# A change to a kernel

A Trainium2 kernel in Tile. Each change is traced through the code before it is run; then its result is given, and at the end why.

## The inputs

From the reference program:

~~~python
D_MODEL = 1024
BATCH = 1
SEQ = 256
DEPTH = 2
HEAD_DIM = 64
A_HEADS = 8
A_KV = 2
B_HEADS = 8
B_KV = 2
C_HEADS = 16
D_FF = 2816
GRID_W = 64
Q_BLOCK = 128
WINDOW = 128
NA_KH = 8
NA_KW = 16
ROPE_THETA = 10000.0
EPS = 1e-6
EVEN_IN = (A_HEADS + 2 * A_KV + B_HEADS + 2 * B_KV) * HEAD_DIM
EVEN_OUT = (A_HEADS + B_HEADS) * HEAD_DIM
ODD_IN = 3 * C_HEADS * HEAD_DIM
ODD_OUT = C_HEADS * HEAD_DIM
NEG_INF = -1e30
DEPTH_2 = 1
N_ATTN_HEADS = 8
ATTN_HEAD_DIM = 64
ATTN_WIDTH = N_ATTN_HEADS * ATTN_HEAD_DIM
N_REC_HEADS = 4
REC_HEAD_DIM = 128
REC_WIDTH = N_REC_HEADS * REC_HEAD_DIM
D_MIX = ATTN_WIDTH + REC_WIDTH
IN_COLS = 3 * ATTN_WIDTH + N_ATTN_HEADS + 4 * REC_WIDTH
CONV_WIDTH = 3
FOX_BLOCK = 128
HGRN_CHUNK = 64
LN_EPS = 1e-5
RMS_EPS = 1e-6
DEEPNORM_ALPHA = (2.0 * DEPTH_2) ** 0.25
DEEPNORM_BETA = (8.0 * DEPTH_2) ** -0.25
_drawn_inputs = setup_inputs
def setup_inputs(seed=0):
    out = dict(first_inputs(seed))
    for name, value in second_inputs(seed + 1).items():
        if name != "x":
            out[name + "_2"] = value
    return out
def setup_inputs(seed=0):
    import zlib
    import numpy as np
    out = dict(_drawn_inputs(seed))
    spreads = {}
    factors = {'a_q_norm': 6.509,
     'a_k_norm': 7.196,
     'b_sink': 8.0,
     'c_rel_bias': 3.087,
     'fox_f_bias_2': 4.666,
     'fox_norm_g_2': 3.433,
     'hgrn_norm_g_2': 6.089,
     'ln_mix_b_2': 2.846,
     'conv_b_2': 8.0,
     'ln_ffn_b_2': 2.737}
    for name, (base, spread) in spreads.items():
        noise = np.random.default_rng([zlib.crc32(name.encode()), seed]).standard_normal(out[name].shape)
        drawn = base * np.exp(spread * noise) if base else spread * noise
        out[name] = __import__('jax').numpy.asarray(drawn.astype(out[name].dtype))
    for name, factor in factors.items():
        out[name] = (out[name] * factor).astype(out[name].dtype)
    return out
~~~

## The kernel

This version passes the check below. Parts that the changes do not touch are left out, as marked.

~~~python
from contextlib import ExitStack
import numpy as np
import concourse.bass as bass
import concourse.tile as tile
from concourse import mybir
from concourse.masks import make_identity
F32 = mybir.dt.float32
F32R = mybir.dt.float32r
AF = mybir.ActivationFunctionType
ALU = mybir.AluOpType
AX = mybir.AxisListType
P = 128
T = 256
D = 1024
DFF = 2816
KD = D // P
KF = DFF // P
BLK = 1024
NSLOT = 22
LOOK = 6
NWB = 5
NRAW = 5
NC1 = 14
NC2 = 7
WARM = 18
NDEF = 6
DEF_STEPS = [0, 0, 0, 1, 1, 1, 0, None, 1] + [i for i in range(2, NDEF) for _ in range(4)]
ORD = ["q0", "va", "q1", "k2", "q2", "k3", "q3", "sg"]
COLS = ["ffn1_norm0", "mix_norm0", "ffn2_norm0", "ffn1_norm1", "mix_norm1", "ffn2_norm1",
        "final_norm", "ln_emb_g", "ln_emb_b", "fox_g", "hgrn_g", "ln_mix_g", "ln_mix_b",
        "conv0", "conv1", "conv2", "convb"]
COLW = [8] * 9 + [4, 4, 8, 8] + [44] * 4
COLO = {n: int(sum(COLW[:i])) for i, n in enumerate(COLS)}
NCOL = int(sum(COLW))
def _wt(w, c0):
    return w[:, c0:c0 + P].reshape(KD, P, P).transpose(1, 0, 2).reshape(1, P, BLK)
def _ws(w):
    n = w.shape[1]
    assert n == 512
    k = w.shape[0] // P
    return w.reshape(k // 2, 2, P, n).transpose(0, 2, 1, 3).reshape(k // 2, P, BLK)
def _wd(w):
    k, m = w.shape[0] // P, w.shape[1] // P
    t = w.reshape(k, P, m, P).transpose(2, 0, 1, 3).reshape(m * k // 8, 8, P, P)
    return t.transpose(0, 2, 1, 3).reshape(m * k // 8, P, BLK)
def _wo(w):
    h = w.shape[0] // 2
    return np.concatenate([_wd(w[:h]), _wd(w[h:])])
def _ffn_blocks(wg, wu, wd):
    out = []
    for i in range(KF):
        out += [_wt(wg, i * P), _wt(wu, i * P)]
    out.append(_wd(wd))
    return np.concatenate(out)
def stage_blocks(stage, a):
# ... lines 56 to 72 left out
    if stage == "mix2":
# ... lines 74 to 79 left out
        for d in ORD:
            if len(d) == 2 and d[1].isdigit():
                out.append(_wt(w, (qa if d[0] == "q" else ka) + int(d[1]) * P))
            else:
                c = {"va": va, "sg": gr}[d]
                out.append(_ws(w[:, c:c + 512]))
        wo = a["w_o_2"][0]
        return np.concatenate(out + [_wd(wo[:512, :768]), _wd(wo[512:, :768]), _wd(wo[:, 768:])])
    if stage == "ffn2":
        w, wd = a["w_up_2"][0], a["w_down_2"][0]
        out = []
        for i in range(KF):
            out += [_wt(w, i * P), _wt(w, DFF + i * P)]
        t = np.concatenate([wd[:, c:c + 256].reshape(KF, P, 256) for c in (512, 768)])
        t = t.reshape(KF // 2, 4, P, 256).transpose(0, 2, 1, 3).reshape(KF // 2, P, BLK)
        return np.concatenate(out + [_ws(wd[:, :512]), t])
    raise KeyError(stage)
HORD = [0, 4, 1, 5, 2, 6, 3, 7]
ON_POOL = {"mix1": (0, 32, 4)}
STAGE_NBLK = {"ffn10": 66, "ffn20": 66, "ffn11": 66, "ffn21": 66, "mix0": 20, "mix1": 32, "mix2": 36, "ffn2": 66}
def _rope_tables():
    f = np.float32
    def cs(pos, dim):
        inv = (f(10000.0) ** (-np.arange(0, dim, 2, dtype=f) / f(dim))).astype(f)
        ang = (pos.astype(f)[:, None] * inv[None, :]).astype(f)
        return np.cos(ang).astype(f), np.sin(ang).astype(f)
# ... lines 106 to 115 left out
def _band_mask():
    q, k = np.arange(T)[:, None], np.arange(T)[None, :]
    m = np.where(np.abs(q - k) <= 128, 0.0, -1e30).astype(np.float32)
    return np.ascontiguousarray(m.reshape(2, P, T).transpose(1, 0, 2)).reshape(P, 512)
def mix0_inputs(a):
    sw = np.concatenate([np.arange(16, 32), np.arange(16), np.arange(48, 64), np.arange(32, 48)])
    g = [a["a_q_norm"][0], a["a_q_norm"][0][sw], a["a_k_norm"][0], a["a_k_norm"][0][sw]]
    g = np.concatenate(g + [a["b_sink"][0][HORD]])
    return {"m0tab": np.concatenate([_rope_tables(), _band_mask()], 1),
            "m0row": np.ascontiguousarray(np.broadcast_to(g, (P, g.size)))}
def col_inputs(a):
    c = lambda v: v.reshape(-1, P).T
    return np.ascontiguousarray(np.concatenate([
        c(a["ffn1_norm"][0]), c(a["mix_norm"][0]), c(a["ffn2_norm"][0]),
        c(a["ffn1_norm"][1]), c(a["mix_norm"][1]), c(a["ffn2_norm"][1]),
        c(a["final_norm"]), c(a["ln_emb_g_2"]), c(a["ln_emb_b_2"]),
        c(a["fox_norm_g_2"][0]), c(a["hgrn_norm_g_2"][0]),
        c(a["ln_mix_g_2"][0]), c(a["ln_mix_b_2"][0]),
        c(a["conv_w_2"][0, 0]), c(a["conv_w_2"][0, 1]), c(a["conv_w_2"][0, 2]),
        c(a["conv_b_2"][0])], axis=1))
def mix1_inputs(a):
    q, k = np.arange(T)[:, None], np.arange(T)[None, :]
    cs = np.clip(q % 64 - 8, 0, 48)
    inside = (k % 64 >= cs) & (k % 64 < cs + 16)
    ri = k // 64 - q // 64 + 7
    ci = np.clip(k % 64 - q % 64 + 15, 0, 30)
    b = np.where(inside, a["c_rel_bias"][0][:, ri, ci], np.float32(-1e30)).reshape(KD, 2, 2, P, T)
    return {"m1bias": np.ascontiguousarray(b.transpose(0, 3, 1, 2, 4)).reshape(KD, P, BLK)}
LEVELS = [64, 32, 16, 8, 4, 2, 1]
# ... lines 145 to 160 left out
def ffn2_inputs(a):
    return {"f2g": np.ascontiguousarray(a["ln_ffn_g_2"].reshape(1, D)),
            "f2b": np.ascontiguousarray(a["ln_ffn_b_2"].reshape(1, D))}
def host_arrays(a, stages):
    w = np.concatenate([stage_blocks(s, a) for s in stages])
    x = a["x"].reshape(T, KD, P).transpose(2, 1, 0)
    return {"wst": w, "xT": np.ascontiguousarray(x), "cols": col_inputs(a), **mix0_inputs(a), **mix1_inputs(a),
            **mix2_inputs(a), **ffn2_inputs(a)}
class K:
    def __init__(self, tc, ctx, aps, stages):
        self.tc, self.nc, self.aps, self.ctx = tc, tc.nc, aps, ctx
        pool = lambda n, b, **k: ctx.enter_context(tc.tile_pool(name=n, bufs=b, **k))
        self.cp = pool("const", 1)
        self.wp = pool("wp", 1)
# ... lines 175 to 180 left out
        self.raw, self.ready = {}, {}
        self.start = {s: sum(STAGE_NBLK[r] for r in stages[:i]) for i, s in enumerate(stages)}
        self.next_unit = self.next_prep = self.cur = 0
        self.n6 = 5
        self.look, self.behind = LOOK, None
    def slot(self, name, dt=F32):
        t = self.sp.tile([P, BLK], dt, tag="slot", name=name, bufs=NSLOT)
        return t
    def tmp(self, tag, n, bufs=2, dt=F32):
        if n == T:
            return self.tp.tile([P, T], dt, tag="c1", name=tag, bufs=NC1)
        if n == 2 * T:
            return self.tp.tile([P, 2 * T], dt, tag="c2", name=tag, bufs=NC2)
        return self.tp.tile([P, n], dt, tag=tag, name=tag, bufs=bufs)
    def mm_ps(self):
        return self.pp.tile([P, 512], F32, tag="mm", name="mm", bufs=4)
    def six_ps(self):
        self.n6 = (self.n6 + 1) % 6
        return self.sc_ps() if self.n6 >= 4 else self.mm_ps()
    def sc_ps(self):
        return self.pp.tile([P, 512], F32, tag="sc", name="sc", bufs=2)
    def aux_ps(self):
        return self.pp.tile([P, 512], F32, tag="tr", name="aux", bufs=2)
    def load_unit(self, parts=1):
        if self.next_unit >= self.nblk:
            return
        u = self.next_unit
        self.next_unit += 1
        r = self.wp.tile([P, BLK], F32, tag="raw", name="raw", bufs=NRAW)
        n = BLK // parts
        for c in range(0, BLK, n):
            self.nc.sync.dma_start(out=r[:, c:c + n], in_=self.aps["wst"][u][:, c:c + n])
        self.raw[u] = r
    def load_part(self, i):
        if i == 0:
            self.raw[0] = self.wp.tile([P, BLK], F32, tag="raw", name="raw", bufs=NRAW)
            self.next_unit += 1
        c = slice(i * BLK // 2, (i + 1) * BLK // 2)
        self.nc.sync.dma_start(out=self.raw[0][:, c], in_=self.aps["wst"][0][:, c])
    def load_late(self, out, src):
        with self.tc.issue_after(self.first_norm.ins):
            self.nc.gpsimd.dma_start(out=out, in_=src)
    def on_pool(self, b):
        for s, (p0, p1, m) in ON_POOL.items():
            n = b - self.start[s]
            if p0 <= n < p1 and n % m == 0:
                return True
        return False
    def prep_parts(self, parts):
# ... lines 230 to 232 left out
        wh = self.wp.tile([P, BLK], F32R, tag="wh", name="wh", bufs=NWB)
        wl = self.wp.tile([P, BLK], F32R, tag="wl", name="wl", bufs=NWB)
# ... lines 235 to 242 left out
    def prep(self, parts=1):
# ... lines 244 to 248 left out
        wh = self.wp.tile([P, BLK], F32R, tag="wh", name="wh", bufs=NWB)
        wl = self.wp.tile([P, BLK], F32R, tag="wl", name="wl", bufs=NWB)
# ... lines 251 to 258 left out
    def block(self):
        b = self.cur
        self.cur += 1
        with ExitStack() as st:
            for i in self.behind or ():
                st.enter_context(self.tc.issue_after(i.ins))
            while self.next_prep < min(self.nblk, b + self.look):
                self.prep()
        return self.ready.pop(b)
    def mm2(self, ps, wh, wl, x2, first, last):
        mm = self.nc.tensor.matmul
        if first:
            mm(ps, wh, x2, start=True, stop=False)
        mm(ps[:, :T], wl, x2[:, :T], start=False, stop=False, skip_group_check=True)
        if not first:
            mm(ps, wh, x2, start=False, stop=last)
    def mm3(self, ps, wh, wl, xh, xl, first, last):
        mm = self.nc.tensor.matmul
        mm(ps, wh, xh, start=first, stop=False)
        mm(ps, wh, xl, start=False, stop=False)
        mm(ps, wl, xh, start=False, stop=last)
    def proj_t(self, ps):
        wh, wl = self.block()
        for k in range(KD):
            s = slice(k * P, (k + 1) * P)
            if ps.shape[1] == 2 * T:
                self.mm2(ps, wh[:, s], wl[:, s], self.x2(k), k == 0, k == KD - 1)
            else:
                self.mm3(ps, wh[:, s], wl[:, s], self.xh(k), self.xl(k), k == 0, k == KD - 1)
    def proj_n(self, ps, after=None):
        for kb in range(KD // 2):
            wh, wl = self.block()
            for kk in range(2):
                k = 2 * kb + kk
                c = slice(kk * 512, (kk + 1) * 512)
                for tt in range(2):
                    s = slice(tt * P, (tt + 1) * P)
                    xh, xl = self.xh(k)[:, s], self.xl(k)[:, s]
                    self.mm3n(ps[tt], xh, xl, wh[:, c], wl[:, c], k == 0, k == KD - 1)
            if kb == 0 and after is not None:
                after()
            yield
    def mm3n(self, ps, xh, xl, wh, wl, first, last):
        mm = self.nc.tensor.matmul
        mm(ps, xh, wh, start=first, stop=False)
        mm(ps, xh, wl, start=False, stop=False)
        mm(ps, xl, wh, start=False, stop=last)
    @staticmethod
    def hi(t, k):
        return t[k // 2][:, (k % 2) * 2 * T:(k % 2) * 2 * T + T]
    @staticmethod
    def lo(t, k):
        return t[k // 2][:, (k % 2) * 2 * T + T:(k % 2 + 1) * 2 * T]
    @staticmethod
    def both(t, k):
        return t[k // 2][:, (k % 2) * 2 * T:(k % 2 + 1) * 2 * T]
    def xh(self, k):
        return self.hi(self.xs, k)
    def xl(self, k):
        return self.lo(self.xs, k)
    def x2(self, k):
        return self.both(self.xs, k)
    def x(self, k):
        return self.xt[:, k * T:(k + 1) * T]
    def col(self, n, j):
        o = COLO[n] + j
        return self.cols[:, o:o + 1]
    def setup(self):
        nc = self.nc
        self.xt = self.cp.tile([P, KD * T], F32, name="xt")
        self.cols = self.cp.tile([P, NCOL], F32, name="cols")
        nc.scalar.dma_start(out=self.cols[:, :COLW[0]], in_=self.aps["cols"][:, :COLW[0]])
        nc.scalar.preload_act_table_set("natural_log_exp_and_others")
        self.ones = self.cp.tile([P, P], F32, name="ones")
# ... lines 333 to 346 left out
        self.ident = self.cp.tile([P, P], F32, name="ident")
        make_identity(nc, self.ident)
        self.eye = {1.0: self.ident}
        self.eps = self.cp.tile([P, 3], F32, name="eps")
# ... lines 351 to 353 left out
    def norm_begin(self):
        self.xs = [self.slot(f"xs{i}", F32R) for i in range(KD // 2)]
    def norm_tile(self, j, gain):
        self.norm_split(j, gain)
        self.norm_sum(j)
    def norm_split(self, j, gain):
        nc = self.nc
        g = self.col(gain, j)
        a = nc.scalar.activation(self.xh(j), self.x(j), AF.Copy, scale=g)
        v = nc.vector.scalar_tensor_tensor(out=self.xl(j), in0=self.x(j), scalar=g,
                                           in1=self.xh(j).bitcast(F32), op0=ALU.mult, op1=ALU.subtract)
        self.last_split = a, v
    def norm_sum_first(self):
        nc = self.nc
        for j in range(KD):
            sq = self.tmp("sq", T)
            with self.tc.issue_after(self.last_split[0].ins):
                nc.scalar.activation(sq, self.x(j), AF.Square)
            if j:
                acc = self.tmp("acc", T)
                with self.tc.issue_after(self.last_split[1].ins):
                    e = nc.gpsimd if j == KD - 1 else nc.vector
                    self.last_acc = e.tensor_tensor(out=acc, in0=sq, in1=self.acc, op=ALU.add)
                if j < KD - 1:
                    self.early = self.last_acc
                self.acc = acc
            else:
                self.acc = sq
        self.first_norm = self.last_acc
    def norm_sum(self, j):
        nc = self.nc
        sq = self.tmp("sq", T)
        nc.gpsimd.tensor_tensor(out=sq, in0=self.x(j), in1=self.x(j), op=ALU.mult)
        if j:
            acc = self.tmp("acc", T)
            self.last_acc = nc.gpsimd.tensor_tensor(out=acc, in0=sq, in1=self.acc, op=ALU.add)
            self.acc = acc
        else:
            self.acc = sq
    def stat_cols(self, maps):
        ps = self.aux_ps()
        n = len(maps)
        for tt in range(2):
            for i, a in enumerate(maps):
                self.nc.tensor.matmul(ps[:, tt * n + i:tt * n + i + 1], a[:, tt * P:(tt + 1) * P],
                                      self.ones[:, 0:1], start=True, stop=True)
        return ps[:, :2 * n]
    def rsqrt(self, ss, scale, out, eps=0):
        nc = self.nc
        n = out.shape[1]
        y, u, t = [self.tmp(f"nw{i}", 16, 3)[:, :n] for i in range(3)]
        nc.scalar.activation(u, ss, AF.Identity, scale=scale, bias=self.eps[:, eps:eps + 1])
        nc.scalar.activation(y, u, AF.Ln)
        nc.scalar.activation(y, y, AF.Exp, scale=-0.5)
        nc.gpsimd.tensor_tensor(out=t, in0=y, in1=y, op=ALU.mult)
        nc.gpsimd.tensor_tensor(out=t, in0=t, in1=u, op=ALU.mult)
        nc.gpsimd.tensor_scalar(out=t, in0=t, scalar1=-0.5, scalar2=1.5, op0=ALU.mult, op1=ALU.add)
        nc.gpsimd.tensor_tensor(out=out, in0=t, in1=y, op=ALU.mult)
        return out
    def bcast_in(self, cols, sign=(1.0,)):
        dg = self.tmp("dg", len(cols) * T)
        for i, c in enumerate(cols):
            for tt in range(2):
                o = i * T + tt * P
                self.nc.scalar.activation(dg[:, o:o + P], self.eye[sign[i]], AF.Copy, scale=c[:, tt:tt + 1])
        return dg
    def bcast_out(self, dg, name):
        n = dg.shape[1]
        ps = self.aux_ps()
        self.nc.tensor.matmul(ps[:, :n], self.ones, dg, start=True, stop=True)
        out = self.tmp(name, n)
        self.nc.scalar.activation(out, ps[:, :n], AF.Copy)
        return out
    def bcast(self, cols, name):
        return self.bcast_out(self.bcast_in(cols), name)
    def norm_end(self, bcast=True):
        ss = self.stat_cols([self.acc])
        self.rcol = self.rsqrt(ss, 1.0 / D, self.tmp("rc", 2, 2))
        if bcast:
            self.rb = self.bcast([self.rcol], "rb")
    def norm_bcast(self):
        nc = self.nc
        ps = self.aux_ps()[:, :T]
        nc.tensor.matmul(ps, self.ones, self.acc, start=True, stop=True)
        u, y, t = [self.tmp(f"nb{i}", T) for i in range(3)]
        nc.scalar.activation(u, ps, AF.Identity, scale=1.0 / D, bias=self.eps[:, 0:1])
        nc.scalar.activation(y, u, AF.Ln)
        nc.scalar.activation(y, y, AF.Exp, scale=-0.5)
        nc.vector.scalar_tensor_tensor(out=t, in0=y, scalar=-0.5, in1=y, op0=ALU.mult, op1=ALU.mult)
        nc.vector.tensor_tensor(out=t, in0=t, in1=u, op=ALU.mult)
        self.rb = self.tmp("rb", T)
        nc.vector.scalar_tensor_tensor(out=self.rb, in0=t, scalar=1.5, in1=y, op0=ALU.add, op1=ALU.mult)
    def ln_exp_tables(self):
        with self.tc.issue_after(self.last_act.ins):
            self.nc.scalar.preload_act_table_set("natural_log_exp_and_others")
    def ffn(self, next_gain, first=False):
        nc = self.nc
        h2 = [self.slot(f"h{i}", F32R) for i in range(KF // 2)]
        if not first:
            self.norm_bcast()
        for i in range(KF):
            pg = self.six_ps()
            if i == 0 and first:
                self.look = 2
                self.proj_t(pg)
                self.norm_sum_first()
                self.norm_bcast()
                self.look = LOOK
            else:
                self.proj_t(pg)
            pu = self.six_ps()
            self.proj_t(pu)
            s = self.tmp("s", T)
            self.fold(s, pg)
            nc.vector.tensor_tensor(out=s, in0=s, in1=self.rb, op=ALU.mult)
            sg = self.tmp("sg", T)
            self.last_act = nc.scalar.activation(sg, s, AF.Silu)
            hp = self.tmp("hp", T)
            self.fold(hp, pu)
            nc.vector.tensor_tensor(out=hp, in0=hp, in1=sg, op=ALU.mult)
            nc.scalar.activation(self.hi(h2, i), hp, AF.Copy)
            nc.vector.tensor_tensor(out=self.lo(h2, i), in0=hp, in1=self.hi(h2, i).bitcast(F32), op=ALU.subtract)
        self.ln_exp_tables()
        if next_gain is not None:
            self.norm_begin()
        n = 0
        for j in range(KD):
            ps = self.mm_ps()
            for k in range(KF):
                if n % 8 == 0:
                    wh, wl = self.block()
                s = slice((n % 8) * P, (n % 8 + 1) * P)
                n += 1
                self.mm2(ps, wh[:, s], wl[:, s], self.both(h2, k), k == 0, k == KF - 1)
            t = self.tmp("t", T)
            self.fold(t, ps)
            nc.vector.scalar_tensor_tensor(out=t, in0=t, scalar=0.5, in1=self.rb,
                                           op0=ALU.mult, op1=ALU.mult)
            nc.vector.tensor_tensor(out=self.x(j), in0=self.x(j), in1=t, op=ALU.add)
            if next_gain is not None:
                self.norm_tile(j, next_gain)
            else:
                self.trans_tile(j)
    def fold(self, out, ps):
        self.nc.scalar.activation(out, ps[:, T:], AF.Copy)
        self.nc.vector.tensor_tensor(out=out, in0=ps[:, :T], in1=out, op=ALU.add)
    def split_q(self, dst, src, scale):
        for h in range(2):
            own, other = slice(64 * h, 64 * h + 64), slice(64 - 64 * h, 128 - 64 * h)
            self.nc.scalar.activation(dst[own, h], src[own], AF.Copy, scale=scale)
            self.nc.vector.scalar_tensor_tensor(out=dst[other, h], in0=src[own], scalar=scale,
                                                in1=dst[own, h].bitcast(F32), op0=ALU.mult, op1=ALU.subtract)
    def split_k(self, dst, low, src):
        for h in range(2):
            own = slice(64 * h, 64 * h + 64)
            for i in range(2):
                self.nc.scalar.activation(dst[64 * i:64 * i + 64, h], src[own], AF.Copy)
            self.nc.vector.tensor_tensor(out=low[own, h], in0=src[own], in1=dst[own, h].bitcast(F32),
                                         op=ALU.subtract)
    def zero_others(self, t):
        for h in range(2):
            self.nc.gpsimd.memset(t[64 - 64 * h:128 - 64 * h, h].bitcast(F32), 0.0)
    def head_scores(self, q, k, low, h):
        ps = self.sc_ps().rearrange("p (a b) -> p a b", a=2)
        for qt in range(2):
            c = slice(qt * P, (qt + 1) * P)
            if low is None:
                self.nc.tensor.matmul(ps[:, qt], q[:, c], k[:, h], start=True, stop=True)
                continue
            self.nc.tensor.matmul(ps[:, qt], q[:, h, c], k[:, h], start=True, stop=False)
            self.nc.tensor.matmul(ps[:, qt], q[:, h, c], low[:, h], start=False, stop=True)
        return ps
    def head_exp(self, p, nm, den):
        for qt in range(2):
            self.nc.scalar.activation(p[:, qt], p[:, qt], AF.Exp, bias=nm[:, qt:qt + 1],
                                      accum_out=den[:, qt:qt + 1])
    def head_norm(self, p, den):
        nc = self.nc
        rd = self.tmp("rd", 2, 3)
        nc.vector.reciprocal(rd, den)
        for qt in range(2):
            e = nc.gpsimd if qt == 0 else nc.vector
            e.tensor_scalar(out=p[:, qt], in0=p[:, qt], scalar1=rd[:, qt:qt + 1], scalar2=None, op0=ALU.mult)
    def head_T(self, p):
        nc = self.nc
        ps = self.aux_ps().rearrange("p (a b) -> p a b", a=2)
        for qt in range(2):
            for kt in range(2):
                nc.tensor.transpose(ps[:, kt, qt * P:(qt + 1) * P], p[:, qt, kt * P:(kt + 1) * P], self.ident)
        pT = self.tmp("pT", 2 * T).rearrange("p (a b) -> p a b", a=2)
        nc.scalar.activation(pT, ps, AF.Copy)
        return pT
    def pair_pv(self, po, heads):
        for kt in range(2):
            for half, (v, pT) in enumerate(heads):
                self.nc.tensor.matmul(po[half * 64:half * 64 + 64, :T], v[kt], pT[:, kt],
                                      start=kt == 0, stop=kt == 1)
    def split_tile(self, dh, dl, src):
        self.nc.scalar.activation(dh, src, AF.Copy)
        self.nc.vector.tensor_tensor(out=dl, in0=src, in1=dh.bitcast(F32), op=ALU.subtract)
    def attention(self, heads, soft, oh, ol, done):
        n = len(heads)
        st = {}
        for i in range(n + 3):
# ... lines 558 to 567 left out
            j = i - 3
            if 0 <= j < n and st[j][3] == 1:
                po = self.mm_ps()
                t = st[j][2]
                self.pair_pv(po, [(st[o][1], st[o][4]) for o in (j - 1, j)])
                del st[j - 1], st[j]
                self.split_tile(oh(t), ol(t), po[:, :T])
                done.append(t)
            yield
    def mix0(self, next_gain):
# ... lines 578 to 580 left out
        row = self.ap_.tile([P, 264], F32, tag="m0row", name="m0row", bufs=1)
# ... lines 582 to 595 left out
        def proj(dst, after=None):
            ps = [self.mm_ps() for _ in range(2)]
            yield from self.proj_n(ps, after)
            for tt in range(2):
                nc.scalar.activation(dst[:, tt], ps[tt], AF.Copy, scale=self.rcol[:, tt:tt + 1])
# ... lines 601 to 614 left out
        def rot(src, dst, h, n, sub):
            for tt in range(2):
                C, S = gq[:, n, tt, 0], gq[:, n, tt, 1]
# ... lines 618 to 625 left out
                SS = S.rearrange("p (g s d) -> p g s d", g=g, s=2).unsqueeze(1).to_broadcast([P, h, g, 2, sub // 2])
# ... lines 627 to 630 left out
        def tr(src, c0):
            ps = self.aux_ps()[:, :T]
            for tt in range(2):
                nc.tensor.transpose(ps[:, tt * P:(tt + 1) * P], src[:, tt, c0:c0 + P], self.ident)
            return ps
# ... lines 636 to 643 left out
        kp = self.ap_.tile([P, 2, T], F32, tag="kp", name="kp", bufs=1)
        self.zero_others(kp)
        kl = self.ap_.tile([P, 2, T], F32R, tag="klo", name="kl", bufs=1)
# ... lines 647 to 649 left out
        def q_in(b):
            if b == 0:
                rq.append(rms(q[0], 8, "q", False))
                rot(q[0], qr[0], 8, 0, 32)
            else:
                rot(q[1], qr[1], 8, 2, 64)
        def k_in(b):
            if b == 0:
                rms(ka, 2, "k", True)
                rot(ka, kr[:, 0], 2, 1, 32)
            else:
                rot(kb, kr[:, 1], 2, 2, 64)
        def k_T(b):
            if b == FIRST:
                ps = tr(kr[:, b], 0)
                for h in range(2):
                    own = slice(64 * h, 64 * h + 64)
                    nc.scalar.activation(kp[own, h], ps[own], AF.Copy)
            else:
                self.split_k(kT, kl, tr(kr[:, b], 0))
        def q_T(b, t):
            if b == FIRST:
                nc.scalar.activation(qp[:, t], tr(qr[b], t * P), AF.Copy, scale=0.125)
            else:
                self.split_q(qT(b, t), tr(qr[b], t * P), 0.125)
        FIRST, SECOND = 1, 0
# ... lines 676 to 688 left out
        OH = lambda t: oh[t // 4][:, (t % 4) * T:(t % 4 + 1) * T]
        OL = lambda t: ol[t // 4][:, (t % 4) * T:(t % 4 + 1) * T]
        den, nm = [self.tmp(n, 32, 1).rearrange("p (g t h) -> p g t h", g=2, t=2) for n in ("gden", "gnm")]
        def soft_a(i, ps, p):
            mx = self.tmp("mx", 2, 3)
            r = rq[0][:, i:16:8]
            nc.vector.tensor_reduce(out=mx, in_=ps, axis=AX.X, op=ALU.max)
            nc.vector.scalar_tensor_tensor(out=nm[:, 0, :, i], in0=mx, scalar=-1.0, in1=r,
                                           op0=ALU.mult, op1=ALU.mult)
            return [r[:, 0:1], r[:, 1:2]]
        def soft_b(i, ps, p):
            mx = self.tmp("mx", 2, 3)
            for qt in range(2):
                nc.vector.tensor_tensor_reduce(out=p[:, qt], in0=ps[:, qt], in1=band[:, qt], scale=1.0,
                                               scalar=-3e38, op0=ALU.add, op1=ALU.max,
                                               accum_out=mx[:, qt:qt + 1])
            nc.vector.tensor_scalar(out=nm[:, 1, :, i], in0=mx, scalar1=-1.0, scalar2=nsink[:, i:i + 1],
                                    op0=ALU.mult, op1=ALU.min)
            return None
# ... lines 708 to 754 left out
        att = group(FIRST)
        self.look = 1
        for _ in proj(q[SECOND]):
            pass
        self.look = LOOK
        for _ in range(6):
            next(att)
        q_in(SECOND)
        for n, _ in enumerate(att):
            if n % 2 == 0 and n < 8:
                q_T(SECOND, n // 2)
        self.interleave(self.out_half(OH, OL, 0, None), group(SECOND))
# ... lines 767 to 769 left out
    def mix1(self, next_gain):
        nc = self.nc
        bias = {}
        def load_bias(t):
            b = self.slot("m1b")
            nc.gpsimd.dma_start(out=b, in_=self.aps["m1bias"][t])
            bias[t] = b.rearrange("p (n k) -> p n k", n=4)
        v = []
        for g in range(2):
# ... lines 779 to 782 left out
            for tt in range(2):
                nc.scalar.activation(vt[:, tt], ps[tt], AF.Copy, scale=self.rcol[:, tt:tt + 1])
            v.append(vt)
            load_bias(g)
        oh = [self.slot(f"oh{i}", F32R) for i in range(2)]
        ol = [self.slot(f"ol{i}", F32R) for i in range(2)]
        OH = lambda t: oh[t // 4][:, (t % 4) * T:(t % 4 + 1) * T]
        OL = lambda t: ol[t // 4][:, (t % 4) * T:(t % 4 + 1) * T]
        qk = {}
        lows = [self.ap_.tile([P, 2, T], F32R, tag=f"kl{i}", name="kl", bufs=1) for i in range(2)]
# ... lines 793 to 823 left out
                if t + 2 < KD:
                    load_bias(t + 2)
            return p
        def head(t, half):
            c = (2 * t + half) % 8 * 64
            return lambda: (*qk[t], [v[t // 4][:, kt, c:c + 64] for kt in range(2)], t, half) if t in qk else None
        main = qkproj()
        for _ in range(8):
            next(main)
        done = []
        att = self.attention([head(t, half) for t in range(KD) for half in range(2)], soft, OH, OL, done)
        self.interleave(main, att, stop_main=True)
        while len(done) < 4:
            next(att)
        self.interleave(self.out_half(OH, OL, 0, None), att)
        self.norm_begin()
        for _ in self.out_half(OH, OL, 1, next_gain):
            pass
    def ln_begin(self):
        self.lacc, self.ln_n = None, 0
    def ln_tile(self, z, w):
        nc = self.nc
        if self.lacc is None:
            self.lacc = z, w
            return
        acc = self.tmp("lacc", 2 * T, 2)
        self.ln_n += 1
        for i, v in enumerate((z, w)):
            e = nc.vector if i == 0 or self.ln_n == KD - 1 else nc.gpsimd
            e.tensor_tensor(out=acc[:, i * T:i * T + T], in0=v, in1=self.lacc[i], op=ALU.add)
        self.lacc = acc[:, :T], acc[:, T:]
        self.sums = acc
    def ln_end(self, eps, g, b):
        blocks = [self.def_proj(i) for i in range(NDEF)]
        with self.tc.manual_schedule(engines={mybir.EngineType.PE}):
            self.norm_begin()
            out, ready, known = [], [], False
            self.look = 1
            for i in DEF_STEPS:
                if i is None:
                    self.behind = self.ln_stats(eps)
                    known, self.look = True, LOOK
                elif next(blocks[i]) is not None:
                    ready.append(i)
                while known and ready:
                    i = ready.pop(0)
                    out.append(self.def_out(i))
                    if i in (1, 3):
                        self.ln_apply(g, b, range(4) if i == 1 else range(4, 8))
        self.behind = None
        return out
    def ln_stats(self, eps):
        nc = self.nc
        ps = self.aux_ps()
        nc.tensor.matmul(ps, self.ones, self.sums, start=True, stop=True)
        r = self.aux_ps()
        m2, u, y, t = [self.tmp(f"ls{i}", T) for i in range(4)]
        nc.scalar.activation(m2, ps[:, :T], AF.Square, scale=1.0 / D)
        nc.vector.scalar_tensor_tensor(out=u, in0=ps[:, T:], scalar=1.0 / D, in1=m2, op0=ALU.mult, op1=ALU.subtract)
        nc.scalar.activation(r[:, :T], ps[:, :T], AF.Copy, scale=1.0 / D)
        nc.vector.tensor_scalar(out=u, in0=u, scalar1=0.0, scalar2=eps, op0=ALU.max, op1=ALU.add)
        nc.scalar.activation(y, u, AF.Ln)
        nc.scalar.activation(y, y, AF.Exp, scale=-0.5)
        nc.vector.scalar_tensor_tensor(out=t, in0=y, scalar=0.5, in1=y, op0=ALU.mult, op1=ALU.mult)
        nc.vector.tensor_tensor(out=t, in0=t, in1=u, op=ALU.mult)
        v = nc.vector.scalar_tensor_tensor(out=r[:, T:], in0=t, scalar=1.5, in1=y, op0=ALU.subtract, op1=ALU.mult)
        mA = self.tmp("mA", 2 * T)
        nc.scalar.activation(mA[:, :T], ps[:, :T], AF.Copy, scale=1.0 / D)
        a = nc.scalar.activation(mA[:, T:], r[:, T:], AF.Copy)
        self.mA = {nc.vector: r, nc.gpsimd: mA}
        return a, v
    def ln_apply(self, g, b, tiles):
        nc = self.nc
        for j in tiles:
            x = self.x(j)
            e = nc.gpsimd if j % 2 else nc.vector
            r = self.mA[e]
            y = self.tmp("ly", T)
            e.tensor_tensor(out=y, in0=r[:, :T], in1=x, op=ALU.subtract)
            e.tensor_tensor(out=y, in0=y, in1=r[:, T:], op=ALU.mult)
            nc.scalar.activation(self.xh(j), y, AF.Identity, scale=self.col(g, j), bias=self.col(b, j))
            nc.scalar.activation(x, y, AF.Identity, scale=self.col(g, j), bias=self.col(b, j))
            nc.vector.tensor_tensor(out=self.xl(j), in0=x, in1=self.xh(j).bitcast(F32), op=ALU.subtract)
    def def_begin(self, g, b):
        nc = self.nc
        self.dps = {}
        self.dh = [self.slot(f"dh{i}", F32R) for i in range(3)]
        self.dl = [self.slot(f"dl{i}", F32R) for i in range(3)]
        for i in range(3):
            n = min(3, KD - 3 * i)
            for o, c in ((256, g), (257, b)):
                src = self.cols[:, COLO[c] + 3 * i:COLO[c] + 3 * i + n].unsqueeze(2)
                dh = self.dh[i][:, :774].rearrange("p (k c) -> p k c", k=3)[:, :n, o:o + 1]
                dl = self.dl[i][:, :774].rearrange("p (k c) -> p k c", k=3)[:, :n, o:o + 1]
                nc.vector.tensor_copy(dh, src)
                nc.vector.tensor_tensor(out=dl, in0=src, in1=dh.bitcast(F32), op=ALU.subtract)
    def def_tile(self, j, gain):
        nc = self.nc
        o = (j % 3) * 258
        h, l = self.dh[j // 3][:, o:o + T], self.dl[j // 3][:, o:o + T]
        nc.scalar.activation(h, self.x(j), AF.Copy, scale=gain)
        nc.vector.scalar_tensor_tensor(out=l, in0=self.x(j), scalar=gain, in1=h.bitcast(F32),
                                       op0=ALU.mult, op1=ALU.subtract)
    def def_proj(self, i):
        ps = self.six_ps()
        self.dps[i] = ps
        wh, wl = self.block()
        for k in range(KD):
            s = slice(k * P, (k + 1) * P)
            o = (k % 3) * 258
            self.mm3(ps[:, :258], wh[:, s], wl[:, s], self.dh[k // 3][:, o:o + 258],
                     self.dl[k // 3][:, o:o + 258], k == 0, k == KD - 1)
            if k % 2 == 1:
                yield i if k == KD - 1 else None
    def def_out(self, i):
        nc = self.nc
        ps = self.dps.pop(i)
        wb = self.tmp("wgb", 2, 4)
        nc.vector.tensor_copy(wb, ps[:, 256:258])
        v = self.tmp("dv", T)
        r = self.mA[nc.vector]
        nc.vector.scalar_tensor_tensor(out=v, in0=self.mA[nc.gpsimd][:, :T], scalar=wb[:, 0:1], in1=ps[:, :T],
                                       op0=ALU.mult, op1=ALU.subtract)
        nc.vector.tensor_tensor(out=v, in0=v, in1=r[:, T:], op=ALU.mult)
        return v, wb[:, 1:2]
    def trans_tile(self, j):
        nc = self.nc
        if j == 0:
            self.ln_begin()
            self.def_begin("ln_emb_g", "ln_emb_b")
            self.g2, self.gg = self.tmp("g2", KD, 1), self.tmp("gg", KD, 1)
            g = self.cols[:, COLO["final_norm"]:COLO["final_norm"] + KD]
            with self.tc.issue_after(self.early.ins):
                nc.vector.tensor_tensor(out=self.g2, in0=g, in1=g, op=ALU.mult)
                nc.vector.tensor_scalar(out=self.g2, in0=self.g2, scalar1=1e-5, scalar2=None, op0=ALU.add)
                nc.vector.tensor_tensor(out=self.gg, in0=g, op=ALU.mult,
                                        in1=self.cols[:, COLO["ln_emb_g"]:COLO["ln_emb_g"] + KD])
        x, g = self.x(j), self.col("final_norm", j)
        z, w = self.tmp("lz", T, 2), self.tmp("lw", T, 2)
        nc.vector.scalar_tensor_tensor(out=w, in0=x, scalar=self.g2[:, j:j + 1], in1=x, op0=ALU.mult, op1=ALU.mult)
        self.def_tile(j, self.gg[:, j:j + 1])
        nc.scalar.activation(z, x, AF.Copy, scale=g)
        self.ln_tile(z, w)
        nc.scalar.activation(x, x, AF.Copy, scale=g)
    def trans(self):
        return self.ln_end(1e-11, "ln_emb_g", "ln_emb_b")
    def mix2(self, first):
        nc = self.nc
        ALPHA = 2.0 ** 0.25
        fa = self.ap_.tile([P, 64], F32, tag="m2fa", name="m2fa", bufs=1)
        self.load_late(fa, self.aps["m2fa"])
        fb = self.ap_.tile([P, 1], F32, tag="m2fb", name="m2fb", bufs=1)
        self.load_late(fb[:8], self.aps["m2fb"])
        tri = self.ap_.tile([P, P], F32, tag="m2tri", name="m2tri", bufs=1)
        self.load_late(tri, self.aps["m2tri"])
        msk = self.ap_.tile([P, BLK], mybir.dt.uint8, tag="m2msk", name="m2msk", bufs=1)
# ... lines 980 to 984 left out
        for tt in range(2):
            pf = self.slot("patf")
            nc.gpsimd.dma_start(out=pf, in_=self.aps["m2pat"][tt])
            pat.append((pf, self.slot("patr", F32R)))
        qrT = self.slot("qrT").rearrange("p (h t) -> p h t", h=4)
        for t in range(4):
            v, b = first[t]
            self.last_act = nc.scalar.activation(qrT[:, t], v, AF.Silu, bias=b)
        fq, fk = [self.slot(n).rearrange("p (h t) -> p h t", h=4) for n in ("fq", "fk")]
        for t in range(2):
            v, b = first[4 + t]
            nc.scalar.activation(fk[:, t], v, AF.Identity, bias=b)
        self.ln_exp_tables()
        with self.tc.issue_after(self.last_act.ins):
            for pf, pr in pat:
                nc.scalar.activation(pr, pf, AF.Copy)
        pat = [pr for _, pr in pat]
        ps = self.aux_ps()
        for k in range(KD):
            nc.tensor.matmul(ps[:8, :T], fa[:, k * 8:(k + 1) * 8], self.x(k), start=k == 0, stop=k == KD - 1)
        nf, na, ng = [self.tmp(n, T, 1)[:8] for n in ("s", "sg", "hp")]
        nc.vector.tensor_scalar(out=nf, in0=ps[:8, :T], scalar1=fb[:8], scalar2=-1.0, op0=ALU.add, op1=ALU.mult)
        nc.vector.scalar_tensor_tensor(out=na, in0=nf, scalar=-1.0, in1=nf, op0=ALU.mult, op1=ALU.min)
# ... lines 1008 to 1014 left out
        scr = self.dp.tile([8, T], F32, name="scr")
# ... lines 1016 to 1035 left out
        def projn(dst, fn=AF.Copy):
            ps = [self.mm_ps() for _ in range(2)]
            yield from self.proj_n(ps)
            for tt in range(2):
                nc.scalar.activation(dst[:, tt], ps[tt], fn)
# ... lines 1041 to 1051 left out
        va = nat("va")
        sg = nat("sgr")
        made = {"k0", "k1"}
        def main():
            for d in ORD:
                if d == "va":
                    yield from projn(va)
                    made.add(d)
                    continue
                if d == "sg":
                    g = projn(sg)
                    while fox in live:
                        yield
# ... lines 1065 to 1074 left out
        def hgrn_a():
            for h in range(4):
                while h > len(done) + 1:
                    yield
                E = [self.slot(f"E{tt}").rearrange("p (l t) -> p l t", l=8) for tt in range(2)]
# ... lines 1080 to 1101 left out
        def hgrn_b():
            for h in range(4):
                while h not in hE:
                    yield
                E = hE.pop(h)
                k3 = kT[:, h].rearrange("p (t c) -> p t c", t=2)
                q3 = qrT[:, h].rearrange("p (t c) -> p t c", t=2)
                A = self.ap_.tile([P, 3, P], F32, tag="A", name="A", bufs=2)
                nc.gpsimd.memset(A, 0.0)
                for l2 in range(4):
                    ps = self.six_ps().rearrange("p (a b) -> p a b", a=2)
                    for li in range(2):
                        l = 2 * l2 + li
# ... lines 1115 to 1129 left out
                for tt in range(2):
# ... lines 1131 to 1133 left out
                    nc.scalar.activation(jk, ps[:, tt * P:(tt + 1) * P], AF.Square,
                                         accum_out=ssr[:, tt * 4 + h:tt * 4 + h + 1])
                done.append(h)
                yield
        def mixT(dst, src, gain):
            ps = self.aux_ps()
            for tt in range(2):
                nc.tensor.transpose(ps[:, tt * P:(tt + 1) * P], mixn[tt][:, src * P:(src + 1) * P], self.ident)
            self.last_mix = nc.scalar.activation(OH(dst), ps[:, :T], AF.Copy, scale=gain)
            nc.vector.scalar_tensor_tensor(out=OL(dst), in0=ps[:, :T], scalar=gain, in1=OH(dst).bitcast(F32),
                                           op0=ALU.mult, op1=ALU.subtract)
        def hgrn_end(rr):
            for h in range(4):
                for tt in range(2):
                    o = mixn[tt][:, 512 + h * P:512 + (h + 1) * P]
                    nc.vector.scalar_tensor_tensor(out=o, in0=o, scalar=rr[:, tt * 4 + h:tt * 4 + h + 1],
                                                   in1=sg[:, tt, h * P:(h + 1) * P], op0=ALU.mult, op1=ALU.mult)
            for t in range(4):
                mixT(4 + t, 4 + t, self.col("hgrn_g", t))
        kd = self.slot("kd").rearrange("p (h k) -> p h k", h=8)
        kb = [self.slot(f"kb{g}").rearrange("p (h k) -> p h k", h=4) for g in range(2)]
        def fox_bias():
            for g in range(2):
                h = slice(4 * g, 4 * g + 4)
                nc.gpsimd.dma_start(out=kb[g], in_=scr[h, :].partition_broadcast(P))
                t = tri.unsqueeze(1).to_broadcast([P, 4, P])
                nc.gpsimd.tensor_tensor(out=kd[:, h], in0=kb[g][:, :, :P], in1=t, op=ALU.add)
                nc.gpsimd.tensor_tensor(out=kb[g][:, :, P:], in0=kb[g][:, :, P:], in1=t, op=ALU.add)
        den = self.tmp("fden", 16, 1)
        def fox():
            n = 8
            st = {}
            for i in range(n + 3):
                while i < n and not {f"q{i // 2}", f"k{i // 2}"} <= made or i == 3 and "va" not in made:
                    yield
                if i < n:
# ... lines 1170 to 1199 left out
                if 0 <= j < n:
# ... lines 1201 to 1208 left out
                    if j % 4 == 3:
                        g = j // 4
                        rd = self.tmp("frd", 8, 2).rearrange("p (t h) -> p t h", t=2)
                        dv = den.rearrange("p (t h) -> p t h", t=2)[:, :, g * 4:g * 4 + 4]
                        nc.vector.reciprocal(rd, dv)
                        ss = self.tmp("fss", 8, 2)
                        for tt in range(2):
# ... lines 1216 to 1233 left out
        OH = lambda t: oh[t // 4][:, (t % 4) * T:(t % 4 + 1) * T]
        OL = lambda t: ol[t // 4][:, (t % 4) * T:(t % 4 + 1) * T]
# ... lines 1236 to 1238 left out
        live = [fox]
        tick = 0
        while gens:
            for g in list(gens):
                if tick < g[2]:
                    continue
                g[3] += g[1]
                while g[3] >= 10:
                    g[3] -= 10
                    try:
                        next(g[0])
                    except StopIteration:
                        gens.remove(g)
                        if g is fox_run:
                            live.clear()
                        break
            tick += 1
        rr = self.rsqrt(ssr, 1.0 / P, self.tmp("rrr", 8, 1))
        with self.tc.issue_after(self.last_mix.ins):
            for tt in range(2):
                self.last_act = nc.scalar.activation(sg[:, tt], sg[:, tt], AF.Silu)
        self.ln_exp_tables()
        hgrn_end(rr)
        for _ in self.out_half(OH, OL, 0, None, ALPHA, six=True, tiles=range(6)):
            pass
        self.ln_begin()
        self.def_begin("ln_mix_g", "ln_mix_b")
        for _ in self.out_half(OH, OL, 1, None, None, True, tiles=range(6)):
            pass
        for _ in self.out_half(OH, OL, 0, None, ALPHA, True, tiles=range(6, 8), kn=8):
            pass
        return self.ln_end(1e-5, "ln_mix_g", "ln_mix_b")
    def ffn2(self, first):
        nc = self.nc
        h2 = [self.slot(f"h{i}", F32R) for i in range(KF // 2)]
        x2 = [self.slot(f"x2n{i}") for i in range(2)]
        for i in range(KF):
            y = []
            for u in range(2):
                c = u * KF + i
                t = self.tmp("s" if u == 0 else "sg", T)
                if 2 * i + u < len(first):
                    ps, b = first[2 * i + u]
                    nc.scalar.activation(ps, ps, AF.Identity, bias=b)
                else:
                    ps = self.six_ps()[:, :T]
                    self.proj_t(ps)
                nc.scalar.activation(t, ps, AF.Identity, scale=self.col("conv2", c), bias=self.col("convb", c))
                nc.vector.scalar_tensor_tensor(out=t[:, 1:], in0=ps[:, :T - 1], scalar=self.col("conv1", c),
                                               in1=t[:, 1:], op0=ALU.mult, op1=ALU.add)
                nc.vector.scalar_tensor_tensor(out=t[:, 2:], in0=ps[:, :T - 2], scalar=self.col("conv0", c),
                                               in1=t[:, 2:], op0=ALU.mult, op1=ALU.add)
                y.append(t)
            self.last_act = nc.scalar.activation(y[0], y[0], AF.Gelu)
            hp = self.tmp("hp", T)
            nc.gpsimd.tensor_tensor(out=hp, in0=y[0], in1=y[1], op=ALU.mult)
            nc.scalar.activation(self.hi(h2, i), hp, AF.Copy)
            nc.vector.tensor_tensor(out=self.lo(h2, i), in0=hp, in1=self.hi(h2, i).bitcast(F32), op=ALU.subtract)
            if 8 <= i < 16:
                j = i - 8
                ps = self.aux_ps()
                for tt in range(2):
                    nc.tensor.transpose(ps[:, tt * P:(tt + 1) * P], self.x(j)[:, tt * P:(tt + 1) * P], self.ident)
                    nc.scalar.activation(x2[tt][:, j * P:(j + 1) * P], ps[:, tt * P:(tt + 1) * P], AF.Copy,
                                         scale=2.0 ** 0.25)
        self.ln_exp_tables()
        gb = [self.slot(n) for n in ("lng", "lnb")]
        for t, n in zip(gb, ("f2g", "f2b")):
            nc.gpsimd.dma_start(out=t, in_=self.aps[n].to_broadcast([P, D]))
        st = self.tmp("bst", 36, 1).rearrange("p (t h s) -> p t h s", t=2, h=3)
        n = 0
        for gi, (c0, cw) in enumerate(((0, 512), (512, 256), (768, 256))):
            ps = [self.mm_ps()[:, :cw] for _ in range(2)]
            held = []
            for k in range(KF):
                o = n % BLK
                if o == 0:
                    wh, wl = self.block()
                n += cw
                w = wh[:, o:o + cw], wl[:, o:o + cw]
                late = gi == 2 and k >= KF - 16
                if late:
                    held.append((k, w))
                for tt in range(1 if late else 2):
                    self.down(ps[tt], h2, k, tt, w)
# ... lines 1324 to 1353 left out
    def down(self, ps, h2, k, tt, w):
        s = slice(tt * P, (tt + 1) * P)
        self.mm3n(ps, self.hi(h2, k)[:, s], self.lo(h2, k)[:, s], *w, k == 0, k == KF - 1)
    def proj_t_steps(self, ps):
        wh, wl = self.block()
        for k in range(KD):
            s = slice(k * P, (k + 1) * P)
            self.mm3(ps, wh[:, s], wl[:, s], self.xh(k), self.xl(k), k == 0, k == KD - 1)
            if k % 4 == 3:
                yield
    def out_half(self, oh, ol, half, gain, alpha=None, ln=False, six=False, tiles=range(KD), kn=4):
        nc = self.nc
        n = 0
        for j in tiles:
            ps = (self.six_ps() if six else self.mm_ps())[:, :T]
            for k in range(kn):
                if n % 8 == 0:
# ... lines 1371 to 1388 left out
    def interleave(self, main, side, stop_main=False, ratio=1):
        live = [main] + [side] * ratio
        while live:
            for g in list(live):
                if g not in live:
                    continue
                try:
                    next(g)
                except StopIteration:
                    live = [o for o in live if o is not g]
                    if g is main and stop_main:
                        return
    def run(self):
        self.setup()
        self.norm_begin()
        first = self.prep_parts(2)
        for j in range(KD):
            self.norm_split(j, "ffn1_norm0")
            if j % 4 == 1:
                next(first)
        for _ in first:
            pass
        self.ffn("mix_norm0", True)
# ... lines 1412 to 1417 left out
STAGES = ["ffn10", "mix0", "ffn20", "ffn11", "mix1", "ffn21", "mix2", "ffn2"]
def kernel(**inputs):
# ... lines 1420 to 1425 left out
    for n, v in arrays.items():
        aps[n] = nc.dram_tensor(n, v.shape, mybir.dt.from_np(v.dtype), kind="ExternalInput").ap()
    aps["out"] = nc.dram_tensor("out", (1, T, D), F32, kind="ExternalOutput").ap()
# ... lines 1429 to 1434 left out
~~~

## The check

Each version is built for the chip and then run in the instruction-level simulator with its race detector on. The run must end, and the outputs must be finite and agree with the reference within bounds. A version can fail by a data race, a semaphore race, a deadlock, NaN or inf, wrong values, a read of memory that it has not written, or a refusal by the build. The simulator fills memory that was never written with NaN and refuses most reads of bytes that still belong to an earlier tile. Tile gives a tile its slot at its first write; tiles of one tag take their slots in the order in which the code first writes them, while other ready work may be reordered; a deadlock over slots is found when the kernel is built. The race detector takes semaphore waits and drains, with what follows from them, as order. Queue order serves between TensorE's matmuls and transposes, except in the row-tile case below; on another engine it does not order a compute instruction's write after an earlier compute instruction's read, whatever the distance. It also counts as data races, when nothing orders them, two engines on one PSUM bank and 32-partition quadrant, reads included; two matmuls from different row tiles of one tiling mode into one bank and quadrant; and two Pool instructions in which different Q7 cores both read or both write the same 16 partitions, the cores being counted from each operand's start partition. A wait on an engine's compute instruction covers its earlier compute instructions. Most reads of SBUF or PSUM bytes last written under another tensor's name are refused, padding included.

## Change 1, to the kernel above

~~~diff
--- before.py
+++ after.py
@@ -452,25 +452,23 @@
         if not first:
             self.norm_bcast()
         for i in range(KF):
-            pg = self.six_ps()
-            if i == 0 and first:
-                self.look = 2
-                self.proj_t(pg)
-                self.norm_sum_first()
-                self.norm_bcast()
-                self.look = LOOK
-            else:
-                self.proj_t(pg)
-            pu = self.six_ps()
-            self.proj_t(pu)
-            s = self.tmp("s", T)
-            self.fold(s, pg)
+            y = []
+            for u in range(2):
+                ps = self.six_ps()
+                if i + u == 0 and first:
+                    self.look = 2
+                self.proj_t(ps)
+                t = self.tmp("s" if u == 0 else "hp", T)
+                self.fold(t, ps)
+                if i + u == 0 and first:
+                    self.norm_sum_first()
+                    self.norm_bcast()
+                    self.look = LOOK
+                y.append(t)
+            s, hp = y
             nc.vector.tensor_tensor(out=s, in0=s, in1=self.rb, op=ALU.mult)
-            sg = self.tmp("sg", T)
-            self.last_act = nc.scalar.activation(sg, s, AF.Silu)
-            hp = self.tmp("hp", T)
-            self.fold(hp, pu)
-            nc.vector.tensor_tensor(out=hp, in0=hp, in1=sg, op=ALU.mult)
+            self.last_act = nc.scalar.activation(s, s, AF.Silu)
+            nc.vector.tensor_tensor(out=hp, in0=hp, in1=s, op=ALU.mult)
             nc.scalar.activation(self.hi(h2, i), hp, AF.Copy)
             nc.vector.tensor_tensor(out=self.lo(h2, i), in0=hp, in1=self.hi(h2, i).bitcast(F32), op=ALU.subtract)
         self.ln_exp_tables()
@@ -855,6 +853,8 @@
         self.sums = acc
     def ln_end(self, eps, g, b):
         blocks = [self.def_proj(i) for i in range(NDEF)]
+        dv = [self.slot(f"dv{i}") for i in range(2)]
+        self.dv = [dv[i // 4][:, i % 4 * T:(i % 4 + 1) * T] for i in range(NDEF)]
         with self.tc.manual_schedule(engines={mybir.EngineType.PE}):
             self.norm_begin()
             out, ready, known = [], [], False
@@ -940,7 +940,7 @@
         ps = self.dps.pop(i)
         wb = self.tmp("wgb", 2, 4)
         nc.vector.tensor_copy(wb, ps[:, 256:258])
-        v = self.tmp("dv", T)
+        v = self.dv[i]
         r = self.mA[nc.vector]
         nc.vector.scalar_tensor_tensor(out=v, in0=self.mA[nc.gpsimd][:, :T], scalar=wb[:, 0:1], in1=ps[:, :T],
                                        op0=ALU.mult, op1=ALU.subtract)
~~~

### Trace

1. The diff by hunk.
 - Hunk 1, `ffn`: `pg`/`pu` become `ps` in a loop over `u`. Each fold follows its own projection. The tile `sg` goes and Silu runs in place on `s`. Tags: "mm"/"sc" in PSUM, "c1" in SBUF.
 - Hunk 2, `ln_end`: two tiles of tag "slot", named dv0 and dv1, and a list `self.dv` of six [128, 256] views.
 - Hunk 3, `def_out`: `v` is `self.dv[i]` in place of a c1 tile.

2. Hunk 1, first trip (i=0, first=True, u=0). `six_ps()` gives n6 = (5+1)%6 = 0, so an "mm" tile. `self.look = 2` precedes `self.proj_t(ps)`, so `block()` prepares units below b+2, as before. Then `t = self.tmp("s", T)` and `self.fold(t, ps)`. `norm_sum_first`, `norm_bcast` and `self.look = LOOK` follow. For u=1, i+u is 1, so neither branch is taken, and the block call uses LOOK. The units are consumed in the same order: gate 0, up 0, gate 1, and so on. For first=False, `norm_bcast` runs before the loop, so `self.rb` exists either way before `in1=self.rb` is read. That value question closes.

3. Do `s` and `hp` name the right tiles? `y` is rebuilt on each i, u=0 appends the gate and u=1 the up projection, and `s, hp = y` unpacks two entries. For i=21 the same holds. The first `hp` is written by `fold` at u=1, before the multiply. The product is Silu(gate·rb)·up, and the down projection still multiplies by `0.5` and `self.rb`, so the up branch's missing norm factor is supplied there as before.

4. Can the early fold of `s` deadlock over "c1"? First writes within a tag keep code order, so s must be written before the first `sq`. The fold's Scalar write needs the 8 steps of matmuls in `proj_t`. They need `xs` from `norm_split` and the weight pair. None of the printed inputs comes from `sq`, `acc` or `rb`. The bodies of `prep` and `prep_parts` are partly left out, but the printed tags there are "wh" and "wl", and "raw" in `load_unit` and `load_part`. The norm sums may therefore start later, with no cycle back to the fold.

5. Count of c1 in the first trip: s is 1; the chain holds a current sq, the old acc and the new acc, 3; then nb0 to nb2 and rb, 4 at most; hp is 1. Fewer than 8 are needed together, against NC1 = 14, and extra sq tiles are only run-ahead that the chain frees. In a middle trip rb, s and hp are live, with one fewer tile per trip because sg is gone. No shortage appears.

6. PSUM in `fold`: `out, ps[:, T:]` is read by Scalar, then Vector reads `ps[:, :T]` and `in1=out`. Both halves lie in one 2 KiB bank. The Vector instruction needs Scalar's `out`, so the wait on that value separates the two bank reads. The next projection writes another tile: n6=1 gives "mm", and by n6=4,5 "sc". Each tile is one bank, and reuse waits for the release after both fold reads. The Trainium skill's PSUM page makes same-bank access by two engines an error even for reads, and this chain keeps them apart.

7. Silu in place: `activation(s, s, AF.Silu)` reads and writes identical elements on Scalar, one element at a time, with no shifted overlap. It waits on Vector's multiply by rb, and Vector's `in1=s` waits on it. `self.last_act` is still the Silu, so `ln_exp_tables` remains after the last one. The Ln/Exp of `norm_bcast` feed rb and thus precede the first Silu through data. The early fold uses Copy, which the Trainium skill's ScalarE page puts in every set.

8. `first_norm` is still the Pool add at j=7 and `early` the Vector add at j=6. Both anchors exist before `load_late` and `trans_tile` use them. The s and sg tags in `mix2` and `ffn2` are names over the shared c1 pool, so removing sg here leaves nothing dangling.

9. Hunk 2 indices: i=0..3 give dv0 columns 0:256, 256:512, 512:768, 768:1024. i=4,5 give dv1 columns 0:256 and 256:512. `i % 4 * T` parses as (i%4)·256. There is no overlap and nothing out of bounds. The unwritten half of dv1 is in no view.

10. When do dv0 and dv1 take slots? DEF_STEPS: 0,0,0,1,1,1,0 completes block 0, None runs `ln_stats`, and `def_out(0)` then first-writes dv0. Block 1 finishes at the next entry; `def_out(1)` and `ln_apply` of tiles 0..3 write xs0 and xs1. After `def_out(3)` come xs2 and xs3, and `def_out(4)` first-writes dv1.

11. Could 22 slots run out in `trans`? h2 holds 11 and dh/dl 6, which makes 17. Adding dv 2 and xs 4 would be 23. But dv0's write needs `self.mA`, which needs `self.sums` of all eight tiles, which needs every down matmul reading h2. So h2's 11 are free by then, and the need is 6+2+4 = 12. The fixed PE order places the statistics matmul before the remaining `def_proj` steps, and of the tag "slot" those read only dh/dl, already written. No PE step waits for dv.

12. At the start of `mix2`: xs 4, dv 2, patf 2, patr 2, qrT, fq, fk, and possibly dh/dl 6 make 19. Lines 980-984 are left out. dv0 is read by the four Silu calls and dv1 by the two Identity calls. Those need only qrT and fk slots, after which both dv slots free before the E tiles. Later peaks are thus unchanged.

13. The second `ln_end`: oh/ol 4, dh/dl 6, dv 2 and xs 4 make 16 on the printed names. Other tiles of `mix2` feed mixn or the out projection and are done before the statistics. In `ffn2`, xs 4, dv 2, h2 11 and x2n 2 make 19, and lng/lnb would make 21. The dv reads fall at i=0..2, where 2i+u < 6.

14. Is `self.dv` overwritten while in use? The first list's views are consumed in `mix2` before the second `ln_end` rebinds it, and `out` holds the views themselves. Each call makes fresh tiles, so the names carry their own dependencies.

15. Operands: v is fp32 SBUF, written by Vector from SBUF mA and PSUM `ps[:, :T]`, a single PSUM tensor input. The second operation reads v from SBUF and r from PSUM, again one. In `ffn2` the in-place Identity writes 256 columns of one view, and the shifted reads `ps[:, :T - 1]` and `ps[:, :T - 2]` stay in that view. All partitions start at 0.

16. Weighing: no fault has been found. The riskiest new access is dv0's first write in a pool that nominally sums to 23 in `trans`; it closes because `self.mA` depends on `self.sums` and hence on h2's last read. Next is the early fold on c1, closed by the absence of any printed path from sq to the projection. The forecast is that the version passes, with residual doubt in left-out slot users.

Verdict before the run: it passes the check (chance of passing: 90 in 100).

### Result

The version deadlocked.

~~~text
DeadlockException: Deadlock detected!
Tile A_11568 (needed by I-11569, InstMemset from kernel.py::1110) is waiting for a slot of tag 'A' (without tag= or offset=, a tile's tag is its name) of pool 'att' (bufs=2); all of that tag's slots are held by A_11098, A_11354.
Tile wgb_10677 (needed by I-10678, InstTensorCopy from kernel.py::942) is waiting for a slot of tag 'wgb' (without tag= or offset=, a tile's tag is its name) of pool 'tmp' (bufs=4); all of that tag's slots are held by wgb_10502, wgb_10512, wgb_10583, wgb_10618.
Tile mm_10868 (needed by I-10876, InstMatmult from kernel.py::303) is waiting for a slot of tag 'mm' (without tag= or offset=, a tile's tag is its name) of pool 'ps' (bufs=4); all of that tag's slots are held by mm_10646, mm_10681, mm_10768, mm_10769.
Tile wh_10870 (needed by I-10872, InstActivation from kernel.py::254) is waiting for a slot of tag 'wh' (without tag= or offset=, a tile's tag is its name) of pool 'wp' (bufs=5); all of that tag's slots are held by wh_10682, wh_10770, wh_10788, wh_10806, wh_10824.
Tile raw_10874 (needed by I-10875, InstDMACopy from kernel.py::212) is waiting for a slot of tag 'raw' (without tag= or offset=, a tile's tag is its name) of pool 'wp' (bufs=5); all of that tag's slots are held by raw_10686, raw_10774, raw_10792, raw_10810, raw_10828.
If the tiles on a line above must be live at the same time, raise bufs= for their tag or give some of them another tag.
  line 1429, in kernel: with tile.TileContext(nc, schedule_with_timeline_sim=True) as tc, ExitStack() as ctx:
~~~

## Trying a fix

The message says that `wgb_10677`, needed by the `tensor_copy` of `def_out`, finds all four `wgb` slots held. By count this is the fifth tile, `def_out(4)` of the first `ln_end`. The oldest is freed by the `mix2` Silu that reads its `bias=b` and first-writes `qrT`, a tile of tag "slot". The change made `v` of block 4 the first write of dv1, also of tag "slot" and earlier in code. So `qrT` waits for dv1, dv1 for the fifth `wb`, and that one for the Silu. The line `v = self.dv[i]` set it off; the `mm`, `wh`, `raw` and `A` waits likely follow. A repair can let dv1 be written without a release from `mix2`. More `wgb` slots would also do, but dv1's unused columns hold all six pairs without new SBUF.

~~~diff
--- before.py
+++ after.py
@@ -856,4 +856,5 @@
         dv = [self.slot(f"dv{i}") for i in range(2)]
         self.dv = [dv[i // 4][:, i % 4 * T:(i % 4 + 1) * T] for i in range(NDEF)]
+        self.wgb = [dv[1][:, 2 * T + 2 * i:2 * T + 2 * i + 2] for i in range(NDEF)]
         with self.tc.manual_schedule(engines={mybir.EngineType.PE}):
             self.norm_begin()
@@ -939,5 +940,5 @@
         nc = self.nc
         ps = self.dps.pop(i)
-        wb = self.tmp("wgb", 2, 4)
+        wb = self.wgb[i]
         nc.vector.tensor_copy(wb, ps[:, 256:258])
         v = self.dv[i]
~~~

All six pairs now lie in dv1, columns 512 to 523, clear of the views of blocks 4 and 5. The first copy gives dv1 its slot before `qrT`, and no `def_out` waits for a Silu any more. New is an earlier hold on dv1, from block 0 on: 11 + 6 + 1 is 18 of 22 slots in `trans`, and the `h2` tiles are freed by earlier matmuls. Left-out slot users around the second `ln_end` are the remaining risk, a modest one. Chance of passing: 88 in 100.

The patched version passed the check.

The pass confirms the cycle through `wb`, and that dv1 can take its slot already at block 0. It cures the fault: dv0 and dv1 stay slot tiles, and the tag `wgb` goes. The price is an earlier hold on dv1, which the biases of all six blocks now share. Six buffers in `self.tmp("wgb", 2, 4)` were the other place to mend, and no run tried them. The patched version was not run on a chip.

## Why change 1 failed

The deciding rule is the stated one that tiles of one tag are first written in code order: a tile not yet written holds back later tiles of its tag, however many slots are free. Before the change `v` was a "c1" tile, so a stalled `def_out(4)` put nothing ahead of `qrT` in the tag "slot", and the Silu that frees the first `wb` could run.

On a chip. The build stops while the instructions are being ordered, so no program exists and nothing reaches a chip.

The trace in hindsight. Step 12 is where the forecast failed: the Silu and Identity calls "need only qrT and fk slots, after which both dv slots free". It took for granted that dv1 would be first written without waiting for one of those calls. Step 10 had already recorded that `def_out(4)` first-writes dv1, yet steps 10 and 11 tested the "slot" tag and the statistics alone. No step visited the line two above the changed one, `wb = self.tmp("wgb", 2, 4)`: four buffers, six calls, and the column `wb[:, 1:2]` returned for a later reader.

Step 11 counted slots (12 needed of 22), which cannot reveal an order cycle. Its sentence "No PE step waits for dv" is false: `def_out(4)` reads its PSUM tile for the copy of `ps[:, 256:258]` and again for the write of dv1, and the tile is released only after both, so a later projection that needs that PSUM slot waits for dv1.

The `ffn` loop, cleared in steps 2 to 8, stands unchanged in the patched version, so that clearance agrees with the pass.

To carry over. When a change moves a tile to another tag, check first-write order as well as the slot count: for each producer that also waits on another tag, find the reader that frees that tag and see whether it first-writes, or waits for, a later tile of the new tag.
